# A change to a kernel

A Trainium2 kernel in Tile. Each change is traced through the code before it is run; then its result is given, and at the end why.

## The inputs

From the reference program:

~~~python
D_MODEL = 1024
BATCH = 1
SEQ = 1024
DEPTH = 1
DEC_BATCH = 8
DEC_SEQ = 8
PAST_LEN = 4096
PAGE_SIZE = 128
WINDOW = 128
A_HEADS = 8
A_KV_HEADS = 2
A_HEAD_DIM = 64
A_GROUP = A_HEADS // A_KV_HEADS
B_HEADS = 4
B_KEY_DIM = 128
B_VAL_DIM = 128
CONV_W = 4
DN_CHUNK = 64
CONV_DIM = B_HEADS * (2 * B_KEY_DIM + B_VAL_DIM)
D_FF = 2816
EPS = 1e-6
IN_SIZES = (A_HEADS * A_HEAD_DIM, A_KV_HEADS * A_HEAD_DIM, A_KV_HEADS * A_HEAD_DIM,
            CONV_DIM, B_HEADS * B_VAL_DIM, B_HEADS, B_HEADS, D_MODEL, D_MODEL)
IN_DIM = sum(IN_SIZES)
kernel_name = 'hybrid_swa_sink_gated_deltanet_macaron_step'
_drawn_inputs = setup_inputs
def setup_inputs(seed: int = 0) -> dict:
    key = jax.random.key(seed)
    ks = iter(jax.random.split(key, 32))
    def nrm(shape, scale=1.0):
        return scale * jax.random.normal(next(ks), shape, jnp.float32)
    def gain(n):
        return 1.0 + 0.02 * nrm((DEPTH, n))
    win_buf = min(WINDOW, PAST_LEN)
    dt = jnp.exp(jax.random.uniform(next(ks), (DEPTH, B_HEADS), jnp.float32, math.log(1e-3), math.log(1e-1)))
    return {
        'x_prompt': nrm((BATCH, SEQ, D_MODEL)),
        'x_sample': nrm((DEC_BATCH, DEC_SEQ, D_MODEL)),
        'cache_swa_k': nrm((DEPTH, DEC_BATCH, win_buf, A_KV_HEADS, A_HEAD_DIM)),
        'cache_swa_v': nrm((DEPTH, DEC_BATCH, win_buf, A_KV_HEADS, A_HEAD_DIM)),
        'state_conv': nrm((DEPTH, DEC_BATCH, CONV_W - 1, CONV_DIM)),
        'state_delta': nrm((DEPTH, DEC_BATCH, B_HEADS, B_KEY_DIM, B_VAL_DIM), 0.1),
        'ffn1_norm_pre': gain(D_MODEL),
        'ffn1_norm_post': gain(D_MODEL),
        'ffn1_w_up': nrm((DEPTH, D_MODEL, 2 * D_FF), D_MODEL ** -0.5),
        'ffn1_w_down': nrm((DEPTH, D_FF, D_MODEL), D_FF ** -0.5),
        'mix_norm_pre': gain(D_MODEL),
        'mix_norm_post': gain(D_MODEL),
        'w_in': nrm((DEPTH, D_MODEL, IN_DIM), D_MODEL ** -0.5),
        'attn_sinks': nrm((DEPTH, A_HEADS)),
        'conv_w': nrm((DEPTH, CONV_W, CONV_DIM), CONV_W ** -0.5),
        'dn_a_log': jnp.log(jax.random.uniform(next(ks), (DEPTH, B_HEADS), jnp.float32, 1.0, 16.0)),
        'dn_dt_bias': jnp.log(jnp.expm1(dt)),
        'dn_out_norm': gain(B_VAL_DIM),
        'w_branch_a': nrm((DEPTH, A_HEADS * A_HEAD_DIM, D_MODEL), (A_HEADS * A_HEAD_DIM) ** -0.5),
        'w_branch_b': nrm((DEPTH, B_HEADS * B_VAL_DIM, D_MODEL), (B_HEADS * B_VAL_DIM) ** -0.5),
        'w_out': nrm((DEPTH, D_MODEL, D_MODEL), D_MODEL ** -0.5),
        'ffn2_norm_pre': gain(D_MODEL),
        'ffn2_norm_post': gain(D_MODEL),
        'ffn2_w_up': nrm((DEPTH, D_MODEL, 2 * D_FF), D_MODEL ** -0.5),
        'ffn2_w_down': nrm((DEPTH, D_FF, D_MODEL), D_FF ** -0.5),
    }
def setup_inputs(seed=0):
    import zlib
    import numpy as np
    out = dict(_drawn_inputs(seed))
    spreads = {}
    factors = {'ffn1_norm_pre': 2.728,
     'ffn1_norm_post': 4.062,
     'mix_norm_post': 11.21,
     'attn_sinks': 4.174,
     'dn_out_norm': 12.219,
     'ffn2_norm_pre': 17.789,
     'ffn2_norm_post': 34.79}
    for name, (base, spread) in spreads.items():
        noise = np.random.default_rng([zlib.crc32(name.encode()), seed]).standard_normal(out[name].shape)
        drawn = base * np.exp(spread * noise) if base else spread * noise
        out[name] = __import__('jax').numpy.asarray(drawn.astype(out[name].dtype))
    for name, factor in factors.items():
        out[name] = (out[name] * factor).astype(out[name].dtype)
    return out
~~~

## The kernel

This version passes the check below. Parts that the changes do not touch are left out, as marked.

~~~python
from contextlib import ExitStack
import concourse.bass as bass
import concourse.tile as tile
from concourse import mybir
from concourse._compat import with_exitstack
F32 = mybir.dt.float32
F32R = mybir.dt.float32r
AF = mybir.ActivationFunctionType
ALU = mybir.AluOpType
AX = mybir.AxisListType
P = 128
KT = 8
NPR = 1024
NSM = 64
NT = NPR + NSM
CH = ((0, 384), (384, 768), (768, 1088))
NFF = 22
EPS = 1e-6
NEG = -1.0e30
C_TRI, C_NEG, C_AM, C_OFF = 0, 128, 256, 512
C_TRIS, C_NEGS, C_BONE, C_BLK, C_SMC, C_SMN = 640, 704, 768, 832, 840, 968
C_END = 968 + 128
V_N1A, V_N1B, V_MXA, V_MXB, V_N2A, V_N2B = 0, 8, 16, 24, 32, 40
V_CW, V_SK, V_SKS, V_AL, V_DT, V_DN = 48, 96, 104, 106, 110, 114
V_END = 115
U_K, U_V, U_Q, U_QKV, U_Z, U_GA = 0, 1, 2, 6, 18, 22
@with_exitstack
def body(ctx: ExitStack, tc: tile.TileContext, d):
    nc = tc.nc
    PS = bass.MemoryType.PSUM
    cp = ctx.enter_context(tc.tile_pool(name="cp", bufs=1))
    wp = ctx.enter_context(tc.tile_pool(name="wp", bufs=4))
    tp = ctx.enter_context(tc.tile_pool(name="tp", bufs=3))
    pp = ctx.enter_context(tc.tile_pool(name="pp", bufs=3, space=PS))
    dp = ctx.enter_context(tc.tile_pool(name="dp", bufs=1, space=bass.MemoryType.DRAM))
    xp = [ctx.enter_context(tc.tile_pool(name="xp", bufs=2))] * 3
    eye1 = cp.tile([P, 2 * P], F32, tag="eye1", name="eye1")
    vec = cp.tile([P, V_END], F32, tag="vec", name="vec")
    nc.sync.dma_start(vec, d["vec"])
    ident = eye1[:, 0:P]
    ones = eye1[:, P : 2 * P]
    xd = [dp.tile([P, KT, b - a], F32, tag=f"xd{c}", name=f"xd{c}") for c, (a, b) in enumerate(CH)]
    oad = dp.tile([4, P, NT], F32, tag="oad", name="oad")
    obd = dp.tile([4, P, NT], F32, tag="obd", name="obd")
    zd = dp.tile([4, P, NT], F32, tag="zd", name="zd")
    bd = [dp.tile([34, 32, 32], F32, tag=f"bd{i}", name=f"bd{i}") for i in range(12)]
    gd = dp.tile([16, P, NT], F32, tag="gd", name="gd")
    def half(pool, tag, dt, c, name):
        return pool[c].tile([P, 4, CH[c][1] - CH[c][0]], dt, tag=f"{tag}{c}", name=name, bufs=2)
    def whole(pool, tag, dt, c, name):
        return [half(pool, tag, dt, c, f"{name}{c}_{j}") for j in range(2)]
    def at(t, k):
        return t[k // 4][:, k % 4, :]
    def pairs(pool, name):
        return [(whole(pool, "A", F32R, c, f"{name}h"), whole(pool, "B", F32R, c, f"{name}l")) for c in range(3)]
    cnt = [0]
    def uid(s):
        cnt[0] += 1
        return f"{s}_{cnt[0]}"
    def t1():
        return tp.tile([P, 400], F32, tag="T1", name=uid("t1"), bufs=4)
    def t2():
        return tp.tile([P, 384], F32, tag="T2", name=uid("t2"), bufs=2)
    def t3():
        return s2b.tile([P, 384], F32, tag="T3", name=uid("t3"), bufs=2)
    def pa():
        return pp.tile([P, 512], F32, tag="pa", name=uid("pa"))
    def ph():
        return pp.tile([P, 512], F32, tag="ph", name=uid("ph"), bufs=2)
    def py():
        return pp.tile([P, 512], F32, tag="py", name=uid("py"), bufs=2)
    turn = [0]
    def pb():
        turn[0] += 1
        return (ph, py)[turn[0] % 2]()
    def load_w(src, name, parts=1, each=None):
        raw = wp.tile([P, KT, P], F32, tag="raw", name=f"r_{name}", bufs=2)
        hi = wp.tile([P, KT, P], F32R, tag="wh", name=f"h_{name}")
        lo = wp.tile([P, KT, P], F32R, tag="wl", name=f"l_{name}")
        w = KT // parts
        for i in range(parts):
            s = slice(i * w, i * w + w)
            nc.sync.dma_start(raw[:, s, :], src[:, s, :])
            if each:
                each(i)
            nc.scalar.copy(hi[:, s, :], raw[:, s, :])
            nc.vector.tensor_tensor(out=lo[:, s, :], in0=raw[:, s, :], in1=hi[:, s, :].bitcast(F32), op=ALU.subtract)
        return hi, lo
    def gemm(ps, w, xs, c, ks=range(KT), wk=None):
        hi, lo = w
        xh, xl = xs[c]
        n = CH[c][1] - CH[c][0]
        ks = list(ks)
        for i, k in enumerate(ks):
            j = k if wk is None else wk[i]
            first, last = i == 0, i == len(ks) - 1
            nc.tensor.matmul(ps[:, :n], hi[:, j, :], at(xh, k), start=first, stop=False)
            nc.tensor.matmul(ps[:, :n], hi[:, j, :], at(xl, k), start=False, stop=False)
            nc.tensor.matmul(ps[:, :n], lo[:, j, :], at(xh, k), start=False, stop=last)
    def newton(dst, ve, tmp):
        nc.scalar.activation(tmp, dst, AF.Square)
        nc.vector.tensor_tensor(out=tmp, in0=tmp, in1=ve, op=ALU.mult)
        nc.vector.tensor_scalar(out=tmp, in0=tmp, scalar1=-0.5, scalar2=1.5, op0=ALU.mult, op1=ALU.add)
        nc.vector.tensor_tensor(out=dst, in0=dst, in1=tmp, op=ALU.mult)
    epsc = cp.tile([P, 1], F32, tag="epsc", name="epsc")
    nc.vector.memset(epsc, EPS)
    seed = cp.tile([P, 1], F32, tag="seed", name="seed")
    nc.scalar.activation(seed, epsc, AF.Abs_reciprocal_sqrt)
    def po_tile():
        return pp.tile([P, 512], F32, tag="po", name=uid("po"), bufs=1)
    def rtemp(pool, tag, bufs):
        return pool.tile([P, 384], F32, tag=tag, name=uid(tag), bufs=bufs)
    def rms(pool, src, n, dst, scale, nk, urgent=True):
        acc = rtemp(pool, "P1", 2)
        nc.scalar.activation(acc[:, :n], src(0), AF.Square)
        for k in range(1, nk):
            sq = rtemp(pool, "P2", 4)
            if not urgent and k % 2:
                nc.gpsimd.tensor_tensor(out=sq[:, :n], in0=src(k), in1=src(k), op=ALU.mult)
            else:
                nc.scalar.activation(sq[:, :n], src(k), AF.Square)
            nc.vector.tensor_tensor(out=acc[:, :n], in0=acc[:, :n], in1=sq[:, :n], op=ALU.add)
        ps = po_tile()
        with tc.high_priority(offset=4000 if urgent else 0):
            nc.tensor.matmul(ps[:, :n], ones, acc[:, :n], start=True, stop=True)
        tmp = rtemp(pool, "P2", 4)
        nc.scalar.activation(dst, ps[:, :n], AF.Abs_reciprocal_sqrt, scale=scale, bias=epsc)
        nc.vector.tensor_scalar(out=acc[:, :n], in0=ps[:, :n], scalar1=scale, scalar2=EPS, op0=ALU.mult, op1=ALU.add)
        newton(dst, acc[:, :n], tmp[:, :n])
    def split(src, hi, lo):
        nc.scalar.copy(hi, src)
        nc.vector.tensor_tensor(out=lo, in0=src, in1=hi.bitcast(F32), op=ALU.subtract)
    def make_xn(x, xs, wcol, c):
        xh, xl = xs[c]
        for k in range(KT):
            wv = vec[:, wcol + k : wcol + k + 1]
            nc.scalar.activation(at(xh, k), at(x, k), AF.Copy, scale=wv)
            nc.vector.scalar_tensor_tensor(
                out=at(xl, k), in0=at(x, k), scalar=wv, in1=at(xh, k).bitcast(F32), op0=ALU.mult, op1=ALU.subtract
            )
    def post_x(pool, name):
        return [whole(pool, "B", F32, c, name) for c in range(3)]
    def post(pool, ys, gain, xr, xsrc, out=None):
        for c, (a, b) in enumerate(CH):
            n = b - a
            y = ys[c]
            for j in range(2):
                nc.sync.dma_start(xr[c][j], xsrc[c][:, 4 * j : 4 * j + 4, :])
            ry = rtemp(pool, "ry", 2)
            rms(pool, lambda k: at(y, k), n, ry[:, :n], 1.0 / 1024.0, KT)
            for k in range(KT):
                nc.vector.scalar_tensor_tensor(
                    out=at(y, k), in0=at(y, k), scalar=gain[:, k : k + 1], in1=ry[:, :n], op0=ALU.mult, op1=ALU.mult
                )
                eng = nc.vector if out and c == 2 and k % 2 else nc.gpsimd
                eng.tensor_tensor(out=at(y, k), in0=at(y, k), in1=at(xr[c], k), op=ALU.add)
                if out and k % 2:
                    nc.sync.dma_start(out[c][:, k - 1 : k + 1, :], y[k // 4][:, k % 4 - 1 : k % 4 + 1, :])
            yield c
    def spill(y, dst):
        for j in range(2):
            nc.sync.dma_start(dst[:, 4 * j : 4 * j + 4, :], y[j])
    def ffn(up, down, xs, r, pool, tagname, first=None, ahead=None, tail=2):
        y = [whole(pool, "A", F32, c, f"y{tagname}") for c in range(3)]
        G = 2
        NG = NFF // G
        def updo(hh, hl, wg, wu, c, warm=False):
            a, b = CH[c]
            n = b - a
            pg, pu = pa(), pa()
            gemm(pg, wg, xs, c)
            gemm(pu, wu, xs, c)
            s = t1()
            u = t2()
            nc.vector.tensor_tensor(out=s[:, :n], in0=pg[:, :n], in1=r[c], op=ALU.mult)
            nc.scalar.activation(s[:, :n], s[:, :n], AF.Silu)
            if warm:
                nc.scalar.activation(seed, s[:, 0:1], AF.Abs_reciprocal_sqrt, scale=0.0, bias=epsc)
            nc.vector.tensor_tensor(out=u[:, :n], in0=pu[:, :n], in1=r[c], op=ALU.mult)
            nc.vector.tensor_tensor(out=s[:, :n], in0=s[:, :n], in1=u[:, :n], op=ALU.mult)
            nc.scalar.copy(hh, s[:, :n])
            nc.vector.tensor_tensor(out=hl, in0=s[:, :n], in1=hh.bitcast(F32), op=ALU.subtract)
        def downdo(g, hs, wd, c):
            a, b = CH[c]
            n = b - a
            for k in range(KT):
                ps = pb()
                for i in range(G):
                    hi, lo = wd[i]
                    hh, hl = hs[i]
                    nc.tensor.matmul(ps[:, :n], hi[:, k, :], hh, start=i == 0, stop=False)
                    nc.tensor.matmul(ps[:, :n], hi[:, k, :], hl, start=False, stop=False)
                    nc.tensor.matmul(ps[:, :n], lo[:, k, :], hh, start=False, stop=i == G - 1)
                if g == 0:
                    nc.scalar.copy(at(y[c], k), ps[:, :n])
                else:
                    nc.vector.tensor_tensor(out=at(y[c], k), in0=ps[:, :n], in1=at(y[c], k), op=ALU.add)
        def ldu(f, which):
            return load_w(up[which * NFF + f], uid(f"u{tagname}"))
        def ldd(f):
            return load_w(down[f].rearrange("p (k m) -> p k m", m=P), uid(f"d{tagname}"))
        def hq(h, i):
            return h[:, 2 * i, :], h[:, 2 * i + 1, :]
        for g in range(NG - tail):
            fs = [g * G + i for i in range(G)]
            h = [half(pool, "B", F32R, c, f"h{tagname}{g}_{c}") for c in range(3)]
            if g == 0:
                ws = first() if first else [(ldu(f, 0), ldu(f, 1)) for f in fs]
                for c in range(3):
                    for i in range(G):
                        updo(*hq(h[c], i), *ws[i], c)
                        if i == 0 and first:
                            ahead(c + 1)
            else:
                for i, f in enumerate(fs):
                    wg, wu = ldu(f, 0), ldu(f, 1)
                    for c in range(3):
                        updo(*hq(h[c], i), wg, wu, c)
            wd = [ldd(f) for f in fs]
            for c in range(3):
                downdo(g, [hq(h[c], i) for i in range(G)], wd, c)
        for c in range(3):
# ... lines 223 to 229 left out
    wabr = cp.tile([P, KT, 8], F32, tag="wabr", name="wabr")
    wab = cp.tile([P, KT, 16], F32R, tag="wab", name="wab")
    hv1 = cp.tile([P, KT], F32, tag="hv1", name="hv1")
    hv2 = cp.tile([P, KT], F32, tag="hv2", name="hv2")
    nc.vector.tensor_scalar_mul(hv1, vec[:, V_N1B : V_N1B + KT], 0.5)
    nc.vector.tensor_scalar_mul(hv2, vec[:, V_N2B : V_N2B + KT], 0.5)
    def rtile(name):
        return [cp.tile([P, b - a], F32, tag=f"r{c}", name=f"{name}{c}") for c, (a, b) in enumerate(CH)]
    xn1 = pairs(xp, "xa")
    r1 = rtile("r1")
    def region(name, bufs):
        return (
            tc.tile_pool(name=f"{name}a", bufs=bufs, side="left", reuse_waits="tile"),
            tc.tile_pool(name=f"{name}b", bufs=bufs, side="right", reuse_waits="tile"),
        )
    g1 = region("s1", 2)
    with g1[0] as s1a, g1[1] as pt:
        s1 = [s1a, s1a, pt]
        x0 = [whole(s1, "A", F32, c, "x0") for c in range(3)]
        def load_x(c, k):
            nc.sync.dma_start(x0[c][k // 4][:, k % 4 : k % 4 + 2, :], d[f"x{c}"][:, k : k + 2, :])
        def ahead(c):
            if c < 3:
                if c > 0:
                    make_xn(x0[c], xn1, V_N1A, c)
                rms(pt, lambda k: at(x0[c], k), CH[c][1] - CH[c][0], r1[c], 1.0 / 1024.0, KT, urgent=False)
        def first():
# ... lines 257 to 260 left out
            make_xn(x0[0], xn1, V_N1A, 0)
            with tc.high_priority(offset=500):
                ahead(0)
            w1 = [(wg, wu), (load_w(d["up1"][1], "wg1"), load_w(d["up1"][NFF + 1], "wu1"))]
# ... lines 265 to 269 left out
        def unit(u, name):
            return load_w(win[u], name)
        nc.sync.dma_start(wabr, d["wab"])
        nc.scalar.copy(wab[:, :, 0:8], wabr)
        nc.vector.tensor_tensor(out=wab[:, :, 8:16], in0=wabr, in1=wab[:, :, 0:8].bitcast(F32), op=ALU.subtract)
        y1, xr1 = ffn(d["up1"], d["dn1"], xn1, r1, s1, "a", first=first, ahead=ahead)
        wk = unit(U_K, "k")
# ... lines 277 to 285 left out
    SL = [(s2a if k < 11 else s2b).tile([P, NT], F32, tag=f"s{k}", name=f"s{k}") for k in range(16)]
    cst = s2b.tile([P, C_END], F32, tag="cst", name="cst")
    nc.sync.dma_start(cst, d["cst"])
    YA = SL[2:6] + SL[0:2] + SL[6:8]
    HA = SL[8:16]
    atok = cp.tile([P, 9, 8], F32, tag="atok", name="atok")
    nc.vector.memset(atok, 0.0)
    kT, vT = YA[4], YA[5]
    qs = cp.tile([P, 8, 4, 8], F32, tag="qs", name="qs")
    def do_ab(c):
# ... lines 296 to 303 left out
        ab = t1()
        with tc.high_priority(offset=20000):
            nc.vector.tensor_tensor(out=ab[:16, :n], in0=ps[:16, :n], in1=r2[c][:16, :], op=ALU.mult)
        pst = pb()
# ... lines 308 to 314 left out
    def do_kv(dst, w, c):
        a, b = CH[c]
        ps = pa()
        gemm(ps, w, xn2, c)
        with tc.high_priority(offset=20000):
            nc.vector.tensor_tensor(out=dst[:, a:b], in0=ps[:, : b - a], in1=r2[c], op=ALU.mult)
    def do_q(t, w, c):
# ... lines 322 to 324 left out
        e = min(b, NPR)
        with tc.high_priority(offset=20000):
            nc.vector.scalar_tensor_tensor(
                out=YA[t][:, a:e], in0=ps[:, : e - a], scalar=0.125, in1=r2[c][:, : e - a], op0=ALU.mult, op1=ALU.mult
# ... lines 329 to 335 left out
    hvd = cp.tile([P, 1], F32, tag="hvd", name="hvd")
# ... lines 337 to 353 left out
    for nm, w in (("a", 36), ("x", 36), ("e", 36), ("u", 36), ("w", 36), ("z", 36), ("g", 36), ("beta", 36), ("bh", 36), ("gc", 36), ("gl", 36), ("kds", 36), ("bg", 36), ("gtot", 32), ("gts", 32), ("nea", 4)):
        tk[nm] = s2b.tile([P, w], F32, tag=f"tk_{nm}", name=f"tk_{nm}")
    def v94(t):
        return t.rearrange("p (c h) -> p c h", h=4)
# ... lines 358 to 397 left out
    nc.scalar.activation(tk["gts"], psg[:, 128:160], AF.Exp)
    nc.vector.tensor_tensor(out=tk["kds"], in0=tk["gl"], in1=tk["gc"], op=ALU.subtract)
    nc.scalar.activation(tk["kds"], tk["kds"], AF.Exp)
    nc.scalar.activation(tk["gtot"], tk["gl"][:, 0:32], AF.Exp)
# ... lines 402 to 404 left out
    vts = cp.tile([NSM, P], F32, tag="vts", name="vts")
    for hlf in range(2):
        ps = py()
        for j in range(4):
            n = hlf * 4 + j
            nc.tensor.transpose(ps[:, j * P : (j + 1) * P], vT[:, n * P : (n + 1) * P], ident)
        nc.scalar.copy(vtok[:, hlf * 512 : hlf * 512 + 512], ps)
    ps = py()
    nc.tensor.transpose(ps[:NSM, :P], vT[:, NPR:NT], ident)
    nc.scalar.copy(vts, ps[:NSM, :P])
    for b in range(8):
        nc.sync.dma_start(d["vso"][b, 120:128, :], vts[b * 8 : b * 8 + 8, :])
    def st():
        return cp.tile([P, 16], F32, tag="st", name=uid("st"), bufs=4)
    sbr = YA[7][:, :1024].rearrange("p (i c) -> p i c", c=512)
    ptr = YA[5][:, :1024].rearrange("p (i c) -> p i c", c=512)
    def softmax(s3, sk, sm, j):
        w = s3.shape[2]
        nc.vector.tensor_reduce(out=sm[:, 0:j], in_=s3, op=ALU.max, axis=AX.X)
        nc.vector.tensor_tensor(out=sm[:, 0:j], in0=sm[:, 0:j], in1=sk, op=ALU.max)
        nc.vector.tensor_tensor(out=sm[:, 4 : 4 + j], in0=sk, in1=sm[:, 0:j], op=ALU.subtract)
        nc.vector.tensor_scalar_mul(sm[:, 2 : 2 + j], sm[:, 0:j], -1.0)
        nc.scalar.activation(sm[:, 4 : 4 + j], sm[:, 4 : 4 + j], AF.Exp)
# ... lines 428 to 435 left out
    def att_s(it):
        n, g2, tp2 = items[it]
        lo, hi = 64 * g2, 64 * g2 + 64
        k0 = 128 if n == 0 else 0
        ps = py()
        for j in range(2):
            nc.tensor.matmul(
                ps[:, j * 256 + k0 : j * 256 + 256],
                YA[tp2 * 2 + j][lo:hi, n * P : n * P + P],
                kT[lo:hi, (n - 1) * P + k0 : (n + 1) * P],
                start=True,
                stop=True,
# ... lines 448 to 457 left out
    def att_o(it):
        n, g2, tp2 = items[it]
        lo, hi = 64 * g2, 64 * g2 + 64
        sb = sbr[:, it % 2, :]
        if n not in pos:
# ... lines 463 to 471 left out
        ptb = ptr[:, it % 2, :]
        nc.scalar.copy(ptb[:, h2s[0] * 256 : 512], pt[:, h2s[0] * 256 : 512])
        for h2 in h2s:
            blk = n - 1 + h2
            nc.tensor.matmul(
                po[lo:hi, tp2 * 256 : tp2 * 256 + 256],
                vtok[:, blk * P + lo : blk * P + hi],
                ptb[:, h2 * 256 : h2 * 256 + 256],
                start=h2 == h2s[0],
                stop=h2 == 1,
            )
        if g2 == 1 and tp2 == 1:
            for t in range(4):
                nc.scalar.copy(YA[t][:, n * P : n * P + P], po[:, t * P : t * P + P])
    def attention_prompt():
        for it in range(len(items)):
            att_s(it)
            if it > 0:
                att_o(it - 1)
        att_o(len(items) - 1)
        for t in range(4):
            nc.sync.dma_start(oad[t, :, :NPR], YA[t][:, :NPR])
    def attention_sample():
        kc, vc = YA[5], YA[7]
        nc.sync.dma_start(vc[:, :NPR].rearrange("p (b c) -> p b c", c=P), d["vc"].rearrange("b k c -> k b c"))
        nc.sync.dma_start(kc[:, :NPR].rearrange("p (b c) -> p b c", c=P), d["kc"])
        pos = po_tile()
        for it in range(4):
            bg2, g2 = it // 2, it % 2
            lo, hi = 64 * g2, 64 * g2 + 64
            ps = py()
            for b4 in range(4):
                b = bg2 * 4 + b4
                ql = qs[lo:hi, b, :, :].rearrange("p t k -> p (t k)")
                nc.tensor.matmul(ps[32 * b4 : 32 * b4 + 32, 0:128], ql, kc[lo:hi, b * P : b * P + P], start=True, stop=True)
                nc.tensor.matmul(ps[32 * b4 : 32 * b4 + 32, 128:192], ql, kT[lo:hi, NPR:NT], start=True, stop=True)
            sb = YA[6][:, it * 256 : it * 256 + 192]
            nc.vector.tensor_tensor(out=sb[:, 0:128], in0=ps[:, 0:128], in1=cst[:, C_SMC : C_SMC + P], op=ALU.add)
            nc.vector.tensor_tensor(
                out=sb[:, 128:192], in0=ps[:, 128:192], in1=cst[:, C_SMN + bg2 * NSM : C_SMN + bg2 * NSM + NSM], op=ALU.add
            )
            softmax(sb.unsqueeze(1), vec[:, V_SKS + g2 : V_SKS + g2 + 1], st(), 1)
            pt = py()
            nc.tensor.transpose(pt[:, 0:128], sb[:, 0:128], ident)
            nc.tensor.transpose(pt[:NSM, 128:256], sb[:, 128:192], ident)
            ptb = YA[0][:, it * 256 : it * 256 + 256]
            nc.scalar.copy(ptb[:, 0:128], pt[:, 0:128])
            nc.scalar.copy(ptb[:NSM, 128:256], pt[:NSM, 128:256])
            nc.tensor.matmul(
                pos[lo:hi, bg2 * 128 : bg2 * 128 + 128], vts[:, lo:hi], ptb[:NSM, 128:256], start=True, stop=False
            )
            for b4 in range(4):
                b = bg2 * 4 + b4
                nc.tensor.matmul(
                    pos[lo:hi, bg2 * 128 + 32 * b4 : bg2 * 128 + 32 * b4 + 32],
                    vc[:, b * P + lo : b * P + hi],
                    ptb[:, 32 * b4 : 32 * b4 + 32],
                    start=False,
                    stop=b4 == 3,
                )
        obs = YA[1][:, :256]
        nc.vector.tensor_copy(
            obs.rearrange("p (t b k) -> p t b k", t=4, b=8), pos[:, :256].rearrange("p (b t k) -> p t b k", t=4, b=8)
        )
        nc.sync.dma_start(oad[:, :, NPR:NT].rearrange("t p q -> p t q"), obs.rearrange("p (t q) -> p t q", t=4))
    ncv = cp.tile([P, 12, 3], F32, tag="ncv", name="ncv")
    nc.vector.memset(ncv, 0.0)
    def conv_unit(u, dst):
        w = unit(U_QKV + u, f"qkv{u}")
        cw = [vec[:, V_CW + u * 4 + j : V_CW + u * 4 + j + 1] for j in range(4)]
        for c, (a, b) in enumerate(CH):
# ... lines 543 to 547 left out
            pre = t1()
            with tc.high_priority(offset=20000):
                nc.vector.tensor_tensor(out=pre[:, 3 : 3 + m], in0=ps[:, :m], in1=r2[c][:, :m], op=ALU.mult)
            nc.vector.tensor_copy(pre[:, 0:3], ncv[:, u, 0:3])
# ... lines 552 to 559 left out
            if c == 2:
                pres = pre[:, 300:388].rearrange("p (b t) -> p b t", t=11)
                sc = cp.tile([P, 24], F32, tag="sc", name=uid("sc"), bufs=2)
                nc.sync.dma_start(sc, d["scv"][:, u, :])
                sn = cp.tile([P, 27], F32, tag="sn", name=uid("sn"), bufs=2)
# ... lines 565 to 584 left out
    def colsum_rsqrt(src, sq, ve, rr, tmp, scale, ps):
        nc.scalar.activation(sq, src, AF.Square)
        for a, b in ((0, 512), (512, 1024), (1024, NT)):
            pq = ps()
            nc.tensor.matmul(pq[:, : b - a], ones, sq[:, a:b], start=True, stop=True)
            nc.scalar.activation(ve[:, a:b], pq[:, : b - a], AF.Identity, scale=scale, bias=epsc)
        nc.scalar.activation(rr, ve, AF.Abs_reciprocal_sqrt)
        newton(rr, ve, tmp)
    def l2(x, A, l2s, ps):
        colsum_rsqrt(x, A[4], A[3], A[5], A[6], 0.25, ps)
        nc.vector.scalar_tensor_tensor(out=x, in0=x, scalar=0.5 * l2s, in1=A[5], op0=ALU.mult, op1=ALU.mult)
    def z_unit(h):
        w = unit(U_Z + h, f"z{h}")
        for c, (a, b) in enumerate(CH):
            n = b - a
            ps = pa()
            gemm(ps, w, xn2, c)
            z = t1()
            with tc.high_priority(offset=20000):
                nc.vector.tensor_tensor(out=z[:, :n], in0=ps[:, :n], in1=r2[c], op=ALU.mult)
            sg = t3()
            nc.scalar.activation(sg[:, :n], z[:, :n], AF.Tanh, scale=0.5)
            nc.vector.scalar_tensor_tensor(out=z[:, :n], in0=sg[:, :n], scalar=1.0, in1=z[:, :n], op0=ALU.add, op1=ALU.mult)
            nc.sync.dma_start(zd[h, :, a:b], z[:, :n])
    def gate_do(i, w, c):
        a, b = CH[c]
        n = b - a
        ps = pa()
        gemm(ps, w, xn2, c)
        z = t1()
        with tc.high_priority(offset=20000):
            nc.vector.tensor_tensor(out=z[:, :n], in0=ps[:, :n], in1=r2[c], op=ALU.mult)
            nc.scalar.activation(z[:, :n], z[:, :n], AF.Tanh, scale=0.5)
        nc.sync.dma_start(gd[i, :, a:b], z[:, :n])
    def gate_unit(i):
        w = unit(U_GA + i, f"ga{i}")
        for c in range(3):
            gate_do(i, w, c)
    def delta_head(h, A, ps):
        q, k, v, M, L, U, QK, R = A
        ar = R[:, :NPR].rearrange("p (i c) -> p i c", c=P)
        mq = s2b.tile([P, 2 * NSM], F32, tag="mq", name=f"mq{h}", bufs=2)
        def tile_of(c):
            w = P if c < 8 else NSM
            return w, slice(c * P, c * P + w), c * 4 + h
        l2(q, A, P ** -0.5, ps)
        l2(k, A, 1.0, ps)
        def wide(t, c0):
            return t[:, c0 * P : c0 * P + 512]
        D, E = R[:, 0:512], R[:, 512:1024]
        for c0 in (0, 4):
# ... lines 636 to 643 left out
            for i in range(4):
                w, cs, ix = tile_of(c0 + i)
                nc.vector.scalar_tensor_tensor(
# ... lines 647 to 649 left out
                    in1=cst[:, C_NEG : C_NEG + P],
                    op0=ALU.subtract,
                    op1=ALU.add,
                )
# ... lines 654 to 660 left out
            for i in range(4):
                w, cs, ix = tile_of(c0 + i)
                nc.tensor.matmul(pk[:, i * P : i * P + P], k[:, cs], k[:, cs], start=True, stop=True)
            nc.scalar.copy(D, pt)
            for i in range(4):
                w, cs, ix = tile_of(c0 + i)
# ... lines 667 to 674 left out
        for c in range(8, 9):
# ... lines 676 to 682 left out
            nc.vector.scalar_tensor_tensor(
                out=Ds, in0=p[:w, 0:w], scalar=tk["gc"][:w, ix : ix + 1], in1=neg, op0=ALU.subtract, op1=ALU.add
            )
            nc.scalar.activation(Ds, Ds, AF.Exp)
# ... lines 687 to 691 left out
            DT = ar[:w, 6, :w]
            nc.scalar.copy(DT, p[:w, 384 : 384 + w])
            nc.vector.scalar_tensor_tensor(
                out=M[:w, cs], in0=p[:w, 128 : 128 + w], scalar=tk["beta"][:w, ix : ix + 1], in1=DT, op0=ALU.mult, op1=ALU.mult
# ... lines 696 to 709 left out
        for c0 in (0, 4):
            for t in (k, v):
                p = ps()
                for i in range(4):
                    nc.tensor.transpose(p[:, i * P : i * P + P], t[:, (c0 + i) * P : (c0 + i + 1) * P], ident)
                nc.scalar.copy(wide(t, c0), p)
        nc.vector.memset(Ld, 0.0)
        nc.vector.memset(U[:34, 0:1024:33], 1.0)
        for j in range(31):
# ... lines 719 to 723 left out
                in1=Ld[:, j : j + 1, 0 : j + 1].to_broadcast([34, m, j + 1]),
                op=ALU.mult,
            )
            nc.vector.tensor_tensor(out=Ld[:, j + 1 :, 0 : j + 1], in0=Ld[:, j + 1 :, 0 : j + 1], in1=tv, op=ALU.subtract)
        nc.sync.dma_start(bl, Ld)
        Ut = Md
        nc.vector.tensor_copy(Ut, Ld.rearrange("p r s -> p s r"))
        nc.sync.dma_start(bu, Ut)
        nc.gpsimd.memset(L, 0.0)
        nc.gpsimd.memset(U, 0.0)
        for b in range(4):
            bs = slice(32 * b, 32 * b + 32)
            nc.sync.dma_start(L3[bs, :, bs], bl[8 * b : 8 * b + 8].rearrange("c r s -> r c s"))
            nc.sync.dma_start(U3[bs, :, bs], bu[8 * b : 8 * b + 8].rearrange("c r s -> r c s"))
        for b in range(2):
            nc.sync.dma_start(U[32 * b : 32 * b + 32, NPR + 32 * b : NPR + 32 * b + 32], bu[32 + b])
        def scale_u(c, Ub):
            w, cs, ix = tile_of(c)
            nc.vector.tensor_scalar_mul(Ub, U[:w, cs], tk["bg"][:w, ix : ix + 1])
            nc.scalar.mul(U[:w, cs], U[:w, cs], tk["bh"][:w, ix : ix + 1])
        for c0 in (0, 4):
            X = D
            Xh = X[:64, :].rearrange("p (i c) -> p i c", c=P)[:, :, 0:64]
            cl = [(c0 + i) * P for i in range(4)]
            p1 = ps()
            for i, a in enumerate(cl):
                nc.tensor.matmul(p1[:, i * P : i * P + P], M[:, a : a + P], U[:, a : a + P], start=True, stop=True)
            nc.scalar.copy(X, p1)
            p2, p3 = ps(), ps()
            for i, a in enumerate(cl):
                nc.tensor.matmul(p2[:, i * P : i * P + P], L[:, a : a + P], X[:, i * P : i * P + P], start=True, stop=True)
            for i, a in enumerate(cl):
                nc.tensor.matmul(p3[:, i * P : i * P + P], X[:, i * P : i * P + P], L[:, a : a + P], start=True, stop=True)
            nc.vector.tensor_tensor(out=wide(U, c0), in0=wide(U, c0), in1=p2, op=ALU.subtract)
            nc.vector.tensor_tensor(out=wide(L, c0), in0=wide(L, c0), in1=p3, op=ALU.subtract)
            p4 = ps()
            for i, a in enumerate(cl):
                nc.tensor.matmul(
                    p4[:64, i * 64 : i * 64 + 64], M[64:128, a : a + 64], U[64:128, a + 64 : a + P], start=True, stop=True
                )
            nc.scalar.copy(Xh, p4[:64, 0:256].rearrange("p (i c) -> p i c", c=64))
            for i, a in enumerate(cl):
                nc.tensor.matmul(
                    p4[:64, 256 + i * 64 : 320 + i * 64], L[0:64, a : a + 64], X[:64, i * P : i * P + 64], start=True, stop=True
                )
            nc.scalar.mul(U3[0:64, c0 : c0 + 4, 64:128], p4[:64, 256:512].rearrange("p (i c) -> p i c", c=64), -1.0)
            for i in range(4):
                scale_u(c0 + i, E[:, i * P : i * P + P])
            p5 = ps()
            for i, a in enumerate(cl):
                nc.tensor.matmul(p5[:, i * P : i * P + P], k[:, a : a + P], E[:, i * P : i * P + P], start=True, stop=True)
            nc.scalar.mul(wide(M, c0), p5, -1.0)
        w, cs, ix = tile_of(8)
        p = ps()
        nc.tensor.transpose(p[:w, 0:128], k[:, cs], ident)
        nc.tensor.transpose(p[:w, 128:256], v[:, cs], ident)
        nc.scalar.copy(ar[:w, 6:8, :], p[:w, 0:256].rearrange("p (i c) -> p i c", c=P))
        Ub = ar[:w, 5, :w]
        scale_u(8, Ub)
        p5 = ps()
        nc.tensor.matmul(p5[:, :w], ar[:w, 6, :], Ub, start=True, stop=True)
        nc.scalar.mul(mq[:, :NSM], p5[:, :w], -1.0)
        S0 = L[:, :NPR].rearrange("p (b e) -> p b e", e=P)
        nc.sync.dma_start(S0, d["sd"][:, h].rearrange("b p e -> p b e"))
        S = None
        for c in range(8):
            w, cs, ix = tile_of(c)
            p = ps()
            nc.tensor.matmul(p[:, 0:128], U[:, cs], v[:, cs], start=True, stop=c == 0)
            if c > 0:
                nc.tensor.matmul(p[:, 0:128], M[:, cs], S, start=False, stop=True)
            vns = ar[:, c % 2, :]
            nc.vector.tensor_scalar_mul(vns, p[:, 0:128], tk["kds"][:, ix : ix + 1])
            vn = ar[:, 2 + c % 2, :]
            nc.scalar.copy(vn, p[:, 0:128])
            nc.tensor.matmul(p[:, 128:256], k[:, cs], vns, start=True, stop=True)
            S2 = ar[:, 4 + c % 2, :]
            if c > 0:
                nc.vector.scalar_tensor_tensor(
                    out=S2, in0=S, scalar=tk["gtot"][:, ix : ix + 1], in1=p[:, 128:256], op0=ALU.mult, op1=ALU.add
                )
            else:
                nc.vector.tensor_copy(S2, p[:, 128:256])
            po = ps()
            if c > 0:
                nc.tensor.matmul(po[:, 0:128], S, q[:, cs], start=True, stop=False)
            nc.tensor.matmul(po[:, 0:128], vn, QK[:, cs], start=c == 0, stop=True)
            nc.scalar.copy(QK[:, cs], po[:, 0:128])
            S = S2
        nc.sync.dma_start(d["dpo"][h], S)
        ss = slice(NPR, NT)
        ix = 32 + h
        p = ps()
        pv = p[:, 0:128].rearrange("p (g b t) -> p b g t", g=2, t=8)
        mqv = mq.rearrange("p (g b t) -> p b g t", g=2, t=8)
        for b in range(8):
            nc.tensor.matmul(pv[:, b], S0[:, b, :], mqv[:, b], start=b == 0, stop=False)
        nc.tensor.matmul(p[:, 0:64], ar[:NSM, 7, :], U[:NSM, ss], start=False, stop=True)
        vnT = ar[:, 0, 0:64]
        nc.scalar.copy(ar[:, 0, :], p[:, 0:128])
        po = ps()
        nc.tensor.transpose(po[:NSM, 0:128], vnT, ident)
        vn, vns = ar[:NSM, 1, :], ar[:NSM, 2, :]
        nc.scalar.copy(vn, po[:NSM, 0:128])
        nc.vector.tensor_scalar_mul(vns, po[:NSM, 0:128], tk["kds"][:NSM, ix : ix + 1])
        nc.tensor.matmul(po[:, 128:192], vn, QK[:NSM, ss], start=True, stop=True)
        nc.vector.tensor_tensor(out=QK[:, ss], in0=po[:, 128:192], in1=ar[:, 0, 64:128], op=ALU.add)
        nc.gpsimd.tensor_tensor(
            out=S0, in0=S0, in1=tk["gts"][:, 8 * h : 8 * h + 8].unsqueeze(2).to_broadcast([P, 8, P]), op=ALU.mult
        )
        for hf in range(2):
            vm = k[:NSM, 512 * hf : 512 * hf + 512]
            nc.vector.tensor_tensor(
                out=vm.rearrange("p (b e) -> p b e", e=P),
                in0=vns.unsqueeze(1).to_broadcast([NSM, 4, P]),
                in1=cst[:NSM, C_BLK + 4 * hf : C_BLK + 4 * hf + 4].unsqueeze(2).to_broadcast([NSM, 4, P]),
                op=ALU.mult,
            )
            p6 = ps()
            nc.tensor.matmul(p6, ar[:NSM, 6, :], vm, start=True, stop=True)
            nc.vector.tensor_tensor(
                out=L[:, 512 * hf : 512 * hf + 512], in0=L[:, 512 * hf : 512 * hf + 512], in1=p6, op=ALU.add
            )
        nc.sync.dma_start(d["dso"][:, h].rearrange("b p e -> p b e"), S0)
        nc.sync.dma_start(U, zd[h])
        colsum_rsqrt(QK, q, k, v, M, 1.0 / P, ps)
        nc.vector.scalar_tensor_tensor(out=QK, in0=QK, scalar=hvd, in1=v, op0=ALU.mult, op1=ALU.mult)
        nc.gpsimd.tensor_tensor(out=QK, in0=QK, in1=U, op=ALU.mult)
        nc.sync.dma_start(obd[h], QK)
    def conv_head(h, A):
        for j in range(3):
            conv_unit(4 * j + h, A[j])
    attention_prompt()
    attention_sample()
    conv_head(0, HA)
    z_unit(0)
    delta_head(0, HA, ph)
    z_unit(1)
    conv_head(1, YA)
    delta_head(1, YA, py)
    z_unit(2)
    z_unit(3)
    for i in range(0, 2):
        gate_unit(i)
    conv_head(2, HA)
    delta_head(2, HA, ph)
    for i in range(2, 5):
        gate_unit(i)
    conv_head(3, YA)
    delta_head(3, YA, py)
    for i in range(5, 12):
        gate_unit(i)
    wg4 = [unit(U_GA + i, f"ga{i}") for i in range(12, 16)]
    for c in range(3):
        for i in range(4):
            gate_do(12 + i, wg4[i], c)
    g2[1].__exit__(None, None, None)
    g2[0].__exit__(None, None, None)
    g3 = region("s3", 2)
    s3a, pt = ctx.enter_context(g3[0]), ctx.enter_context(g3[1])
    s3 = [s3a, s3a, pt]
    oab = pairs(xp, "oab")
    m = pairs(s3, "m")
    for c, (a, b) in enumerate(CH):
        n = b - a
        for t in range(8):
            o = rtemp(pt, "P2", 4)
            nc.sync.dma_start(o[:, :n], (oad if t < 4 else obd)[t % 4, :, a:b])
            split(o[:, :n], at(oab[c][0], t), at(oab[c][1], t))
    def br(dd, w, c):
        a, b = CH[c]
        n = b - a
        pA, pB = pa(), pa()
        gemm(pA, w, oab, c, ks=range(0, 4))
        gemm(pB, w, oab, c, ks=range(4, 8))
        ga, gb = t1(), t2()
        nc.sync.dma_start(ga[:, :n], gd[dd, :, a:b])
        nc.sync.dma_start(gb[:, :n], gd[8 + dd, :, a:b])
        nc.vector.scalar_tensor_tensor(out=ga[:, :n], in0=ga[:, :n], scalar=1.0, in1=pA[:, :n], op0=ALU.add, op1=ALU.mult)
        nc.vector.scalar_tensor_tensor(out=gb[:, :n], in0=gb[:, :n], scalar=1.0, in1=pB[:, :n], op0=ALU.add, op1=ALU.mult)
        nc.vector.tensor_tensor(out=ga[:, :n], in0=ga[:, :n], in1=gb[:, :n], op=ALU.add)
        mh, ml = at(m[c][0], dd), at(m[c][1], dd)
        nc.scalar.mul(mh, ga[:, :n], 0.5)
        nc.vector.scalar_tensor_tensor(
            out=ml, in0=ga[:, :n], scalar=0.5, in1=mh.bitcast(F32), op0=ALU.mult, op1=ALU.subtract
        )
    for q4 in range(2):
        ws = [load_w(d["wbr"][q4 * 4 + i], f"br{q4 * 4 + i}") for i in range(4)]
        for c in range(3):
            for i in range(4):
                br(q4 * 4 + i, ws[i], c)
    y2 = [whole(xp, "A", F32, c, "y2") for c in range(3)]
    xr2 = post_x(xp, "xr2")
    for q4 in range(2):
        ws = [load_w(d["wo"][q4 * 4 + i], f"wo{q4 * 4 + i}") for i in range(4)]
        for c, (a, b) in enumerate(CH):
            for i in range(4):
                ps = pa()
                gemm(ps, ws[i], m, c)
                with tc.high_priority(offset=20000):
                    nc.scalar.copy(at(y2[c], q4 * 4 + i), ps[:, : b - a])
    xn3 = pairs(s3, "xc")
    r3 = rtile("r3")
    for c in post(pt, y2, vec[:, V_MXB : V_MXB + KT], xr2, xd):
        a, b = CH[c]
        make_xn(y2[c], xn3, V_N2A, c)
        rms(pt, lambda k: at(y2[c], k), b - a, r3[c], 1.0 / 1024.0, KT)
        spill(y2[c], xd[c])
    y3, xr3 = ffn(d["up2"], d["dn2"], xn3, r3, xp, "b")
    for c in post(pt, y3, hv2, xr3, xd, [d[f"yo{c}"] for c in range(3)]):
        pass
def _consts():
    import numpy as np
    c = np.zeros((P, C_END), np.float32)
    i = np.arange(P)
    neg = np.float32(NEG)
    tri = i[None, :] >= i[:, None]
    c[:, C_TRI : C_TRI + P] = tri
    c[:, C_NEG : C_NEG + P] = np.where(tri, np.float32(0), neg)
    c[:, C_AM : C_AM + P] = np.where(i[None, :] > i[:, None], np.float32(0), neg)
    c[:, C_AM + P : C_AM + 2 * P] = np.where(i[None, :] <= i[:, None], np.float32(0), neg)
    c[:, C_OFF : C_OFF + P] = (i[None, :] // 32) != (i[:, None] // 32)
    s = np.arange(NSM)
    same = (s[None, :] // 8) == (s[:, None] // 8)
    ts = same & (s[None, :] >= s[:, None])
    c[:NSM, C_TRIS : C_TRIS + NSM] = ts
    c[:NSM, C_NEGS : C_NEGS + NSM] = np.where(ts, np.float32(0), neg)
    c[:NSM, C_BONE : C_BONE + NSM] = same
    c[:NSM, C_BLK : C_BLK + 8] = (s[:, None] // 8) == np.arange(8)[None, :]
    c[:, C_SMC : C_SMC + P] = np.where(i[None, :] > (i[:, None] % 8), np.float32(0), neg)
    for bg in range(2):
        o = C_SMN + bg * NSM
        ok = ((s[None, :] // 8) == (bg * 4 + i[:, None] // 32)) & ((s[None, :] % 8) <= (i[:, None] % 8))
        c[:, o : o + NSM] = np.where(ok, np.float32(0), neg)
    return c
def kernel(**inputs):
    import numpy as np
    import concourse.bacc as _bacc
    import concourse.tile as _tile
    from concourse.bass_utils import run_bass_kernel_spmd as _run
    I = {k: np.asarray(v) for k, v in inputs.items()}
    L0 = lambda k: I[k][0]
    def feat(v):
        return v.reshape(-1, P).T
    def units(w):
        k = w.shape[0] // P
        return np.ascontiguousarray(w.reshape(k, P, -1, P).transpose(2, 1, 0, 3))
    arr = {}
    x = np.concatenate([I["x_prompt"].reshape(NPR, 1024), I["x_sample"].reshape(NSM, 1024)], 0)
    xt = np.ascontiguousarray(x.T).reshape(KT, P, NT).transpose(1, 0, 2)
    for c, (a, b) in enumerate(CH):
        arr[f"x{c}"] = np.ascontiguousarray(xt[:, :, a:b])
    arr["cst"] = _consts()
    arr["eye1"] = np.concatenate([np.eye(P, dtype=np.float32), np.ones((P, P), np.float32)], 1)
    sinks = L0("attn_sinks")
    rep = lambda v: np.broadcast_to(v[None, :], (P, v.shape[0]))
    pidx = np.arange(P)
    cols = [feat(L0(n)) for n in ("ffn1_norm_pre", "ffn1_norm_post", "mix_norm_pre", "mix_norm_post", "ffn2_norm_pre", "ffn2_norm_post")]
    cols.append(L0("conv_w").reshape(4, 12, P).transpose(2, 1, 0).reshape(P, 48))
    cols.append(rep(sinks))
    cols.append(np.stack([sinks[4 * g + (pidx // 8) % 4] for g in range(2)], 1))
    cols += [rep(L0("dn_a_log")), rep(L0("dn_dt_bias")), feat(L0("dn_out_norm"))]
    arr["vec"] = np.ascontiguousarray(np.concatenate(cols, 1))
    for n, a in (("1", "ffn1"), ("2", "ffn2")):
        arr["up" + n] = units(L0(a + "_w_up")).reshape(2 * NFF, P, KT, P)
        arr["dn" + n] = np.ascontiguousarray(L0(a + "_w_down")).reshape(NFF, P, 1024)
    w = L0("w_in")
    perm = np.concatenate([np.concatenate([np.arange(64 * t, 64 * t + 64), np.arange(64 * (t + 4), 64 * (t + 4) + 64)]) for t in range(4)])
    arr["wab"] = np.ascontiguousarray(w[:, 2816:2824].reshape(KT, P, 8).transpose(1, 0, 2))
    win = np.concatenate([w[:, 512:768], w[:, perm], w[:, 768:2816], w[:, 2824:]], 1)
    arr["win"] = units(win)
    wbr = np.concatenate([L0("w_branch_a")[perm], L0("w_branch_b")], 0)
    arr["wbr"] = units(wbr)
    arr["wo"] = units(L0("w_out"))
    arr["kc"] = np.ascontiguousarray(L0("cache_swa_k").reshape(8, P, P).transpose(2, 0, 1))
    arr["vc"] = np.ascontiguousarray(L0("cache_swa_v").reshape(8, P, P))
    arr["scv"] = np.ascontiguousarray(L0("state_conv").reshape(24, 12, P).transpose(2, 1, 0))
    arr["sd"] = np.ascontiguousarray(L0("state_delta"))
    outs = {
        "yo0": (P, KT, CH[0][1] - CH[0][0]), "yo1": (P, KT, CH[1][1] - CH[1][0]), "yo2": (P, KT, CH[2][1] - CH[2][0]), "kpo": (P, P), "vpo": (P, P), "cvo": (P, 12, 27), "dpo": (4, P, P),
        "kso": (8, P, P), "vso": (8, P, P), "dso": (8, 4, P, P),
    }
    nc = _bacc.Bacc("TRN2", target_bir_lowering=False, num_devices=1)
    d, feed = {}, {}
    for n, a in arr.items():
        feed[f"in_{n}_dram"] = a
        d[n] = nc.dram_tensor(f"in_{n}_dram", a.shape, F32, kind="ExternalInput").ap()
    for n, s in outs.items():
        d[n] = nc.dram_tensor(f"out_{n}_dram", s, F32, kind="ExternalOutput").ap()
    with _tile.TileContext(nc) as tc:
        body(tc, d)
    r = _run(nc, [feed], core_ids=[0]).results[0]
# ... lines 1016 to 1031 left out
~~~

## The check

Each version is built for the chip and then run in the instruction-level simulator with its race detector on. The run must end, and the outputs must be finite and agree with the reference within bounds. A version can fail by a data race, a semaphore race, a deadlock, NaN or inf, wrong values, a read of memory that it has not written, or a refusal by the build. The simulator fills memory that was never written with NaN and refuses most reads of bytes that still belong to an earlier tile. Tile gives a tile its slot at its first write; tiles of one tag take their slots in the order in which the code first writes them, while other ready work may be reordered; a deadlock over slots is found when the kernel is built.

## Change 1, to the kernel above

~~~diff
--- before.py
+++ after.py
@@ -83,8 +83,9 @@
             nc.sync.dma_start(raw[:, s, :], src[:, s, :])
             if each:
                 each(i)
-            nc.scalar.copy(hi[:, s, :], raw[:, s, :])
-            nc.vector.tensor_tensor(out=lo[:, s, :], in0=raw[:, s, :], in1=hi[:, s, :].bitcast(F32), op=ALU.subtract)
+            with tc.high_priority(offset=20000):
+                nc.scalar.copy(hi[:, s, :], raw[:, s, :])
+                nc.vector.tensor_tensor(out=lo[:, s, :], in0=raw[:, s, :], in1=hi[:, s, :].bitcast(F32), op=ALU.subtract)
         return hi, lo
     def gemm(ps, w, xs, c, ks=range(KT), wk=None):
         hi, lo = w
@@ -856,23 +857,29 @@
     attention_prompt()
     attention_sample()
     conv_head(0, HA)
+    delta_head(0, HA, ph)
     z_unit(0)
-    delta_head(0, HA, ph)
     z_unit(1)
     conv_head(1, YA)
     delta_head(1, YA, py)
     z_unit(2)
     z_unit(3)
-    for i in range(0, 2):
-        gate_unit(i)
     conv_head(2, HA)
     delta_head(2, HA, ph)
-    for i in range(2, 5):
-        gate_unit(i)
     conv_head(3, YA)
     delta_head(3, YA, py)
-    for i in range(5, 12):
-        gate_unit(i)
+    gate_unit(0)
+    gate_unit(1)
+    gate_unit(2)
+    gate_unit(3)
+    gate_unit(4)
+    gate_unit(5)
+    gate_unit(6)
+    gate_unit(7)
+    gate_unit(8)
+    gate_unit(9)
+    gate_unit(10)
+    gate_unit(11)
     wg4 = [unit(U_GA + i, f"ga{i}") for i in range(12, 16)]
     for c in range(3):
         for i in range(4):
~~~

### Trace

1. The hunks, in order.
 - `load_w`: the `nc.scalar.copy(hi...)` and the `nc.vector.tensor_tensor(out=lo...)` go inside `tc.high_priority(offset=20000)`. Tags touched: `raw` (2 slots), `wh` and `wl` (4 slots each), all in `wp`. The DMA into `raw` and the call `each(i)` stay outside. No shape changes.
 - Driver, first part: `delta_head(0, HA, ph)` moves in front of `z_unit(0)`. Buffers touched, among others: `zd[0]` in DRAM, HA = `SL[8:16]`, tags `pa`, `T1`, `T3`, `mq`, and PSUM tag `ph`.
 - Driver, second part: `gate_unit(0)` and `gate_unit(1)` leave their place before `conv_head(2, HA)`; `gate_unit(2)` to `(4)` leave their place before `conv_head(3, YA)`; all of 0..11 now stand written out after `delta_head(3, YA, py)`. Buffers touched: `gd[0..11]`, `xn2`, `r2`, tags `pa`, `T1`, `raw`, `wh`, `wl`.

2. `load_w`, slots. With `parts=1`, `w` = 8 and the loop has one trip, with `s` = 0:8. The DMA writes `raw`, the copy writes `hi`, the subtraction writes `lo`. Question: can the priority make the copy run ahead of its DMA, or ahead of the matmuls that still read an older `wh` slot? The copy reads `raw[:, s, :]`, so it depends on the DMA; the subtraction reads `hi` and `raw`, so it depends on both. Priority selects among ready work and removes no dependency. The fifth `hi` needs the first `hi`'s slot to be released after its last matmul. Tiles of one tag are first written in code order, so a later `wh` cannot take a slot from an earlier one. With `parts` above 1, a later part writes another slice of the same `hi`, which already has its slot. Operands are unchanged: ScalarE writes F32R into SBUF, and VectorE reads two F32 views that lie in SBUF. The closing lines are the reads `raw[:, s, :]` and `hi[:, s, :].bitcast(F32)`.

3. `load_w`, liveness in the groups of weights. `wg4 = [unit(U_GA + i, ...) for i in range(12, 16)]` keeps 4 pairs live, exactly the 4 slots of `wh` and of `wl`. Before it, `gate_unit(11)` reads its own `w` in `gate_do` for c = 0, 1, 2, all earlier in the code, so its slot comes free without needing `wg4`. At the other end, `br` starts with another 4 loads, after all of `gate_do(12 + i, ...)`. No cycle is visible in these lines. The body of `first` is partly left out, so its own loads are not judged.

4. The moved gate units. `gate_do(i, w, c)` reads `xn2` through `gemm(ps, w, xn2, c)` and `r2[c]`, takes one `pa` and one `T1`, and writes `gd[i, :, a:b]`. First trip: i = 0, c = 0, columns 0:384. Middle: i = 5, c = 1, columns 384:768. Last: i = 11, c = 2, columns 768:1088, so n = 320, within the 400 columns of `T1`. Question: is `xn2` still there at the new place? The unmoved `gate_do(12 + i, wg4[i], c)` reads the same `xn2` and `r2` afterwards, and `oab = pairs(xp, "oab")`, whose tags are A and B in `xp`, is only created later. Question: does anyone read `gd[0..4]` before the new place? The only printed readers are `nc.sync.dma_start(ga[:, :n], gd[dd, :, a:b])` and the `gd[8 + dd, ...]` line in `br`, after `g3` opens. All 16 entries are written before that, and the DRAM dependency through the tile `gd` is kept. The list 0..11 is complete: 2 + 3 + 7 = 12 calls before, 12 after.

5. The moved `delta_head(0, HA, ph)`: inputs from the conv. `conv_head(0, HA)` runs `conv_unit(0, A[0])`, `conv_unit(4, A[1])`, `conv_unit(8, A[2])`, so q, k and v are made before the call, in both versions. The lines of `conv_unit` are partly left out, but its position relative to `delta_head(0)` only loses the intervening `z_unit(0)`, and that unit writes none of HA: it writes `z`, `sg` and `zd[h]`. That input closes.

6. The moved `delta_head(0, HA, ph)`: the z input. Near its end stands `nc.sync.dma_start(U, zd[h])`, with h = 0. Question: who writes `zd[0]` before it? The name is made by `zd = dp.tile([4, P, NT], F32, tag="zd", name="zd")`, which fills nothing. The only printed writer is in `z_unit`: `nc.sync.dma_start(zd[h, :, a:b], z[:, :n])`. Before the change, the order was `z_unit(0)` then `delta_head(0)`: three DMAs wrote columns 0:384, 384:768 and 768:1088, all 1088, and the read followed them. After the change the code order is `conv_head(0, HA)`, `delta_head(0, HA, ph)`, `z_unit(0)`.

7. Could the scheduler restore the old order? Dependencies are recorded as the code issues instructions. The read of `zd[0]` comes first, so the later write in `z_unit(0)` is ordered after the read as write-after-read. The dependency now points the wrong way; no reordering may put the write in front. Is any other `zd` write earlier? `z_unit(1)`, `z_unit(2)`, `z_unit(3)` all follow `delta_head(0)`, and they write rows 1..3. At the moment of the read, not one byte of the row has been written, and the tile has had no first write to give it a slot. The left-out lines sit inside functions, `delta_head` itself among them, or between stages; a hidden fill of `zd[0]` with the right z would be odd, since `z_unit` makes that value and is called for it afterwards.

8. What follows from the read. `U` takes the content of `zd[0]`, and `nc.gpsimd.tensor_tensor(out=QK, in0=QK, in1=U, op=ALU.mult)` multiplies head 0's output by it; `obd[0]` takes the product and reaches `yo0..yo2` through `wbr`. Memory never written holds NaN in the simulator, so had the read been let through, NaN would appear in QK. The read of unwritten bytes is the earlier event, whether the builder objects to the tile without a writer or the simulator meets the DMA.

9. The other heads. `z_unit(1)` stands before `delta_head(1, YA, py)`, and `z_unit(2)` and `z_unit(3)` before `delta_head(2)` and `delta_head(3)`. Each of those reads finds its row written. Only head 0 is affected.

10. Weighing. The priority hunk and the gate moves close on data dependencies and on complete coverage of `gd`. The swap of `delta_head(0)` and `z_unit(0)` leaves `nc.sync.dma_start(U, zd[h])` reading a DRAM row with no write before it, on every schedule. The NaN downstream is a consequence and comes second; a build refusal worded about the unwritten tile would describe the same read. The forecast is a failure by a read of memory never written.

Verdict before the run: it reads memory that it has not written, or goes out of bounds (chance of passing: 2 in 100).

### Result

The version produced NaN or inf.

~~~text
NonfiniteError: zd_80 has 139264 nan elements, 100%
~~~

## Trying a fix

Steps 6 and 7 found this fault. The 139264 NaN elements of `zd_80` are 128 × 1088, exactly the row `zd[0]`, and 100% of it is unwritten at `nc.sync.dma_start(U, zd[h])`. The repair must put `z_unit(0)` before `delta_head(0, HA, ph)`.

~~~diff
--- before.py
+++ after.py
@@ -858,6 +858,6 @@
     attention_sample()
     conv_head(0, HA)
+    z_unit(0)
     delta_head(0, HA, ph)
-    z_unit(0)
     z_unit(1)
     conv_head(1, YA)
~~~

The three stores of `z_unit(0)` cover columns 0:384, 384:768 and 768:1088 before the read, and the other three heads already have that order. The order around head 0 is the one that passed. What the NaN may have hidden is a fault of the parts kept, the priority in `load_w` or the late gate units. Neither adds a tile, and their data dependencies close, so a pass is likely. Chance of passing: 90 in 100.

The patched version passed the check.

The run confirms that the restored order of `z_unit(0)` and `delta_head(0, HA, ph)` cures the fault; the patched version was not run on a chip. It gives up that swap and keeps the priority and the late gate units, which passed together and are not proven singly. Placing `z_unit(0)` before `conv_head(0, HA)` would also write the row in time and keep the delta head directly after its conv; that was not run.

## Why change 1 failed

The deciding rule is that Tile takes the direction of a dependency from the code order, so a write traced after a read waits for that read. It rests on the code and the check's NaN fill. Before the change, the call order of the z unit and the delta head protected the row. A chip would be harmed too (not run): head 0's QK would be multiplied by stale DRAM bytes.

The trace in hindsight. The forecast named the right fault, but not the kind of failure reported: it expected a read of unwritten memory, and the result is given as NaN or inf. Step 6 found the fault, by asking who writes `zd[0]` before `nc.sync.dma_start(U, zd[h])`; step 7 showed that no reordering can help. Steps 8 and 10 are off in one point: they put the NaN downstream, in QK, as a second event, while the message reports NaN in `zd_80` itself. The counts hold: 384 + 384 + 320 = 1088 columns, and 2 + 3 + 7 = 12 gate units.

One clause of step 7, that the tile "has had no first write to give it a slot", rested on a guess for a DRAM tile. The result settles the doubt left open in step 8: it is a report of NaN, and shows no build refusal over a missing writer. The patched version keeps the priority in `load_w` and the late gate units, and its pass agrees with steps 2 and 4.

To carry over. When calls that communicate through a tile, in DRAM or on chip, are reordered, check for each part that is read that its writer is still traced before its reader: Tile orders accesses by the order in the code, so a swapped pair turns a read after write into a write after read.
